# A change to a kernel

A Trainium2 kernel in Tile. Each change is traced through the code before it is run; then its result is given, and at the end why.

## The inputs

From the reference program:

~~~python
D_MODEL = 1024
BATCH = 1
SEQ = 512
DEPTH = 1
A_HEADS = 8
A_KV_HEADS = 2
A_HEAD_DIM = 64
WINDOW = 128
BLOCK = 128
B_HEADS = 8
B_NOPE_DIM = 64
B_ROPE_DIM = 32
B_V_DIM = 64
B_Q_RANK = 768
B_KV_RANK = 256
ROPE_THETA = 10000.0
N_GROUPS = 4
EXPERTS_PER_GROUP = 8
N_EXPERTS = N_GROUPS * EXPERTS_PER_GROUP
EXPERT_FF = 256
TOP_K_IN_GROUP = 2
LN_EPS = 1e-5
RMS_EPS = 1e-6
DEEPNORM_ALPHA = (2 * DEPTH) ** 0.25
DEEPNORM_BETA = (8 * DEPTH) ** -0.25
A_Q_COLS = A_HEADS * A_HEAD_DIM
A_KV_COLS = A_KV_HEADS * A_HEAD_DIM
A_WIDTH = A_HEADS * A_HEAD_DIM
B_WIDTH = B_HEADS * B_V_DIM
MIX_WIDTH = A_WIDTH + B_WIDTH
IN_SPLITS = (A_Q_COLS,
             A_Q_COLS + A_KV_COLS,
             A_Q_COLS + 2 * A_KV_COLS,
             A_Q_COLS + 2 * A_KV_COLS + B_Q_RANK,
             A_Q_COLS + 2 * A_KV_COLS + B_Q_RANK + B_KV_RANK)
IN_COLS = A_Q_COLS + 2 * A_KV_COLS + B_Q_RANK + B_KV_RANK + B_ROPE_DIM
NEG_BIG = -1e30
_drawn_inputs = setup_inputs
def setup_inputs(seed: int = 0) -> dict:
    key = jax.random.key(seed)
    ks = jax.random.split(key, 26)
    L, D = DEPTH, D_MODEL
    f32 = jnp.float32
    def nrm(k, shape, scale):
        return jax.random.normal(k, shape, f32) * scale
    offs = jax.random.randint(ks[1], (BATCH, 1), 0, 4096, dtype=jnp.int32)
    positions = jnp.arange(SEQ, dtype=jnp.int32)[None, :] + offs
    return {
        "x": nrm(ks[0], (BATCH, SEQ, D), 1.0),
        "positions": positions,
        "ln_emb_g": 1.0 + nrm(ks[2], (D,), 0.02),
        "ln_emb_b": nrm(ks[3], (D,), 0.02),
        "w_in": nrm(ks[4], (L, D, IN_COLS), D ** -0.5),
        "a_sink": nrm(ks[5], (L, A_HEADS), 1.0),
        "q_a_norm_g": 1.0 + nrm(ks[6], (L, B_Q_RANK), 0.02),
        "w_q_b": nrm(ks[7], (L, B_Q_RANK, B_HEADS * (B_NOPE_DIM + B_ROPE_DIM)), B_Q_RANK ** -0.5),
        "kv_a_norm_g": 1.0 + nrm(ks[8], (L, B_KV_RANK), 0.02),
        "w_kv_b": nrm(ks[9], (L, B_KV_RANK, B_HEADS * (B_NOPE_DIM + B_V_DIM)), B_KV_RANK ** -0.5),
        "out_norm_a_g": 1.0 + nrm(ks[10], (L, A_WIDTH), 0.02),
        "out_norm_b_g": 1.0 + nrm(ks[11], (L, B_WIDTH), 0.02),
        "w_out": nrm(ks[12], (L, MIX_WIDTH, D), MIX_WIDTH ** -0.5 * DEEPNORM_BETA),
        "ln_attn_g": 1.0 + nrm(ks[13], (L, D), 0.02),
        "ln_attn_b": nrm(ks[14], (L, D), 0.02),
        "w_group": nrm(ks[15], (L, D, N_GROUPS), D ** -0.5),
        "b_group": nrm(ks[16], (L, N_GROUPS), 0.01),
        "w_expert": nrm(ks[17], (L, D, N_EXPERTS), D ** -0.5),
        "b_expert": nrm(ks[18], (L, N_EXPERTS), 0.01),
        "w_gate": nrm(ks[19], (L, N_EXPERTS, D, EXPERT_FF), D ** -0.5),
        "w_up": nrm(ks[20], (L, N_EXPERTS, D, EXPERT_FF), D ** -0.5),
        "w_down": nrm(ks[21], (L, N_EXPERTS, EXPERT_FF, D), EXPERT_FF ** -0.5 * DEEPNORM_BETA),
        "ln_ffn_g": 1.0 + nrm(ks[22], (L, D), 0.02),
        "ln_ffn_b": nrm(ks[23], (L, D), 0.02),
    }
def setup_inputs(seed=0):
    import zlib
    import numpy as np
    out = dict(_drawn_inputs(seed))
    spreads = {}
    factors = {'a_sink': 8.0,
     'q_a_norm_g': 5.322,
     'kv_a_norm_g': 4.053,
     'out_norm_a_g': 42.89,
     'out_norm_b_g': 45.474,
     'b_group': 27.894,
     'b_expert': 8.0,
     'ln_ffn_g': 22.529,
     'ln_ffn_b': 23.212}
    for name, (base, spread) in spreads.items():
        noise = np.random.default_rng([zlib.crc32(name.encode()), seed]).standard_normal(out[name].shape)
        drawn = base * np.exp(spread * noise) if base else spread * noise
        out[name] = __import__('jax').numpy.asarray(drawn.astype(out[name].dtype))
    for name, factor in factors.items():
        out[name] = (out[name] * factor).astype(out[name].dtype)
    return out
~~~

## The kernel

This version passes the check below. Parts that the changes do not touch are left out, as marked.

~~~python
from collections import deque
from contextlib import ExitStack
import numpy as np
import concourse.bass as bass
import concourse.bacc as bacc
import concourse.tile as tile
from concourse.bass import ds
from concourse import mybir
from concourse.bass_utils import run_bass_kernel_spmd
F32 = mybir.dt.float32
F32R = mybir.dt.float32r
BF16 = mybir.dt.bfloat16
I32 = mybir.dt.int32
U32 = mybir.dt.uint32
AF = mybir.ActivationFunctionType
ALU = mybir.AluOpType
AX = mybir.AxisListType
P = 128
S = 512
D = 1024
NT = S // P
NK = D // P
H = 8
NE = 32
FF = 256
CAP = 64
NCOMB = 2
LN_EPS = 1e-5
RMS_EPS = 1e-6
ALPHA = 2.0 ** 0.25
BIG = 1e30
C_ID = 0
C_IOTA = C_ID + 128
C_TOK = C_IOTA + CAP
C_DESC = C_TOK + NT
C_CAPS = C_DESC + NE
C_KEEP = C_CAPS + 7
C_MASK = C_KEEP
C_TRI = C_MASK + 384
C_INVA = C_TRI + 128
C_INVB = C_INVA + 32
C_N = C_INVB + 16
# ... lines 43 to 58 left out
def f32v(ap):
    return ap.bitcast(F32)
def build(tc, A, out, dbg=None):
    nc = tc.nc
    V, SC, PO, PE, SY = nc.vector, nc.scalar, nc.gpsimd, nc.tensor, nc.sync
    top = ExitStack()
    def pool(stack, name, bufs=1, side="left", space=None):
        if space is None:
            return stack.enter_context(tc.tile_pool(name=name, bufs=bufs, side=side, reuse_waits="tile"))
        return stack.enter_context(tc.tile_pool(name=name, bufs=bufs, space=space, reuse_waits="tile"))
    def dump(name, ap):
        if dbg is not None and name in dbg:
            SY.dma_start(out=dbg[name], in_=ap)
    yd = nc.dram_tensor("moe_rows", (2 * S, D), F32, kind="Internal").ap()
    side = deque()
    def tick(width=1):
        for g in list(side)[:width]:
            try:
                next(g)
            except StopIteration:
                side.remove(g)
    with top:
# ... lines 81 to 83 left out
        z = [hp.tile([P, D], F32, name=f"z{t}") for t in range(NT)]
        Mb = [hp.tile([P, NE], BF16, name=f"Mb{t}") for t in range(NT)]
        cnti = hp.tile([P, NE // 2 + 1], I32, name="cnti")
        cmb = [hp.tile([P, NE, 3], F32R, name=f"cmb{t}") for t in range(NT)]
        posm = [hp.tile([P, NE], F32, name=f"posm{t}") for t in range(NT)]
        m1 = pool(top, "m1")
        qall = m1.tile([P, NT, H, P], F32R, name="qall", tag="gu2")
        kall = m1.tile([P, 2, 2, S], F32R, name="kall", tag="dn2")
        vas = ExitStack()
        vap = pool(vas, "va")
        va0 = vap.tile([P, NT, P], F32, name="va0")
# ... lines 95 to 101 left out
        cst = cp.tile([P, C_KEEP], F32, name="cst")
        xs = []
        def load_x(t):
            x_ = lp.tile([P, D], F32, name="xt", bufs=3)
            for i in range(2):
                SY.dma_start(out=x_[:, 512 * i:512 * i + 512], in_=A["x"][0, t * P:(t + 1) * P, 512 * i:512 * i + 512])
            xs.append(x_)
        def bvec(pl, src, n, name):
            t = pl.tile([P, n], F32, name=name)
            SY.dma_start(out=t, in_=src.partition_broadcast(P))
            return t
# ... lines 113 to 116 left out
        def chunk_load(pieces):
            n = sum(w for _, w in pieces)
            hs = []
            for kk in range(2):
                wf = wp.tile([P, 4, 512], F32, name="wf", bufs=2)
# ... lines 122 to 127 left out
                wh = wp.tile([P, 4, 512], F32R, name="wh", bufs=2)
                wl = wp.tile([P, 4, 512], F32R, name="wl", bufs=2)
# ... lines 130 to 132 left out
        ident = cst[:, C_ID:C_ID + P]
# ... lines 134 to 137 left out
        mhalf = cp.tile([P, 4], F32, name="mhalf")
        V.memset(mhalf, -0.5)
        def rsqrt(dst, src, mul, eps, post=None):
            n = dst.shape[-1]
            t = small.tile([P, n], F32, name="rsq_t")
            V.tensor_scalar(t, src, mul, eps, ALU.mult, ALU.add)
            if post is None:
                PO.tensor_tensor(dst, t, mhalf[:, :n], ALU.pow)
            else:
                t2 = small.tile([P, n], F32, name="rsq_t2")
                PO.tensor_tensor(t2, t, mhalf[:, :n], ALU.pow)
                V.tensor_scalar(dst, t2, post, None, ALU.mult)
        def ln_stats(src):
            st = small.tile([P, 2, 6], F32, name="ln_st")
            for i in range(2):
                V.bn_stats(st[:, i, :], src[:, 512 * i:512 * i + 512])
            mv = small.tile([P, 2], F32, name="ln_mv")
            V.bn_aggr(mv, st.rearrange("p a b -> p (a b)"))
            rs = small.tile([P, 1], F32, name="ln_rs")
            rsqrt(rs, mv[:, 1:2], 1.0, LN_EPS)
            return mv, rs
        def layer_norm(src, dst, g, b, tmp, parts=1):
            mv, rs = ln_stats(src)
            w = D // parts
            for i in range(parts):
                sl = slice(w * i, w * i + w)
                V.scalar_tensor_tensor(tmp[:, sl], src[:, sl], mv[:, 0:1], g[:, sl], ALU.subtract, ALU.mult)
                V.scalar_tensor_tensor(dst[:, sl], tmp[:, sl], rs, b[:, sl], ALU.mult, ALU.add)
        def split(src, hi, lo, ev=None):
            SC.copy(hi, src)
            (ev or V).tensor_tensor(lo, src, f32v(hi), ALU.subtract)
        def mm3(ps, ah, al, bh, bl, first, last):
            PE.matmul(ps, ah, bh, start=first, stop=False)
            PE.matmul(ps, ah, bl, start=False, stop=False)
            PE.matmul(ps, al, bh, start=False, stop=last)
        ps = pool(top, "ps", bufs=1, space=bass.MemoryType.PSUM)
        def pmm():
            return ps.tile([P, 512], F32, name="pmm", bufs=2)
        def pwo():
            return ps.tile([P, 512], F32, name="pwo", bufs=2)
        def ptr(dt=F32):
            return ps.tile([P, 512], dt, name="ptr", bufs=2)
        def pac():
            return ps.tile([P, 512], F32, name="pac", bufs=1)
        over = []
        def psd(kind):
            tag = {"sum": "pwo", "turn": "ptr" if over else "psd", "logit": "pac" if over else "psd"}.get(kind, "psd")
            return ps.tile([P, 512], F32, name="psd", tag=tag, bufs=2 if tag in ("ptr", "pwo") else 1)
        flip = [0]
        def pproj():
            flip[0] += 1
            return pwo() if flip[0] % 2 else pmm()
        hth = hpl.tile([P, NK, S], F32R, name="hth")
        htl = hpl.tile([P, NK, S], F32R, name="htl")
        chunks = []
        for t in range(NT):
# ... lines 194 to 197 left out
            tmp = lp.tile([P, D], F32, name="lnt")
# ... lines 199 to 212 left out
        cst2 = tp.tile([P, C_N - C_INVA], F32, name="cst2")
        SY.dma_start(out=cst2, in_=A["cst"][:, C_INVA:])
        posi = tp.tile([P, NT], I32, name="posi")
        SY.dma_start(out=posi, in_=A["positions"][0].rearrange("(t p) -> p t", p=P))
        posf = tp.tile([P, NT], F32, name="posf")
        V.tensor_copy(posf, posi)
        NF = 48
        ang = tp.tile([P, NT, NF], F32, name="ang")
# ... lines 221 to 223 left out
        kf = tp.tile([P, NT, NF], F32, name="kf")
        MAGIC = 12582912.0
# ... lines 226 to 234 left out
        hpi = tp.tile([P, 1], F32, name="hpi")
        V.memset(hpi, float(np.pi / 2))
        sn = tp.tile([P, NT, NF], F32, name="sn")
        cs = tp.tile([P, NT, NF], F32, name="cs")
        SC.activation(sn, ang, AF.Sin)
        V.scalar_tensor_tensor(ang, ang, -1.0, ang, ALU.mult, ALU.max)
        SC.activation(cs, ang, AF.Sin, bias=hpi, scale=-1.0)
        def rope_tab(o, n, mul, nm):
            ct = cqp.tile([P, NT, 2, n], F32, name=f"ct{nm}")
            st = cqp.tile([P, NT, 2, n], F32, name=f"st{nm}")
            for j in range(2):
                V.tensor_scalar(ct[:, :, j, :], cs[:, :, o:o + n], mul, None, ALU.mult)
                V.tensor_scalar(st[:, :, j, :], sn[:, :, o:o + n], mul if j else -mul, None, ALU.mult)
            return ct, st
# ... lines 249 to 251 left out
        def rope(dst, src, tab, t, nh, n, scr, scale=None):
            ct, st = tab
            w = 2 * n
            t1 = scr.tile([P, nh, w], F32, name="rp1")
            t2 = scr.tile([P, nh, w], F32, name="rp2")
# ... lines 257 to 272 left out
        rbias = cp.tile([P, 36], F32, name="rbias")
        SY.dma_start(out=rbias[:, 0:4], in_=A["b_group"][0].partition_broadcast(P))
        SY.dma_start(out=rbias[:, 4:36], in_=A["b_expert"][0].partition_broadcast(P))
        gq = cp.tile([P, 6], F32, name="gq")
        gkv = cp.tile([P, 2], F32, name="gkv")
        goa = cp.tile([P, 4], F32, name="goa")
        gob = cp.tile([P, 4], F32, name="gob")
# ... lines 280 to 283 left out
        identr = cqp.tile([P, P], F32R, name="identr")
        V.tensor_copy(identr, ident)
        zr = tp.tile([P, D], F32, name="zr")
# ... lines 287 to 290 left out
        cth = cqp.tile([P, 8, S], F32R, name="cth")
        ctl = cqp.tile([P, 8, S], F32R, name="ctl")
        ssq = [cqp.tile([P, 4], F32, name=f"ssq{t}") for t in range(NT)]
        rq = [cqp.tile([P, 2], F32, name=f"rq{t}") for t in range(NT)]
        krr = [cqp.tile([P, 32], F32, name=f"krr{t}") for t in range(NT)]
# ... lines 296 to 298 left out
        def chunk(ch):
            n, hs = ch
            for t in range(NT):
                pp = pproj()
                for k in range(NK):
                    wh, wl = hs[k // 4]
                    mm3(pp[:, :n], hth[:, k, t * P:(t + 1) * P], htl[:, k, t * P:(t + 1) * P],
                        wh[:, k % 4, :n], wl[:, k % 4, :n], k == 0, k == NK - 1)
                yield t, pp
        def low_rank(t, pp, kk):
            cq_ = scr.tile([P, 512], F32, name="cqt")
            SC.copy(cq_, pp)
            pt = ptr()
            for k in range(4):
                PE.transpose(pt[:, k * P:(k + 1) * P], cq_[:, k * P:(k + 1) * P], ident)
            o = (slice(None), slice(4 * kk, 4 * kk + 4), slice(t * P, (t + 1) * P))
            split(pt.rearrange("p (a b) -> p a b", a=4), cth[o], ctl[o])
        for t, pp in chunk(chunks[0]):
            jk = scr.tile([P, 512], BF16, name="junk")
            SC.activation(jk, pp, AF.Square, accum_out=ssq[t][:, 0:1])
            low_rank(t, pp, 0)
        for t, pp in chunk(chunk_load([(1280, 512)])):
            for j in range(2):
                jk = scr.tile([P, 512], BF16, name="junk")
# ... lines 323 to 328 left out
        for t, pp in chunk(chunk_load([(1792, 32), (512, 256)])):
            rope(krr[t].unsqueeze(1), pp[:, 0:32].unsqueeze(1), tabb, t, 1, 16, scr)
            kr_ = scr.tile([P, 2, 64], F32, name="kar")
            rope(kr_, pp[:, 32:160].rearrange("p (a b) -> p a b", a=2), tabk, t, 2, 32, scr)
            SC.copy(va0[:, t], pp[:, 160:288])
            k2 = scr.tile([P, 2, 2, 2, 64], F32R, name="ka2")
# ... lines 335 to 345 left out
        for t, pp in chunk(chunk_load([(0, 512)])):
            qr_ = scr.tile([P, H, 64], F32, name="qar")
            rope(qr_, pp.rearrange("p (a b) -> p a b", a=H), tabq, t, H, 32, scr)
            q2 = scr.tile([P, H, 2, 64], F32R, name="qa2")
# ... lines 350 to 360 left out
        kth = bp.tile([96, H, S], F32R, name="kth")
        ktl = bp.tile([96, H, S], F32R, name="ktl")
        qth = bp.tile([96, H, S], F32R, name="qth")
        qtl = bp.tile([96, H, S], F32R, name="qtl")
        vb = [bp.tile([P, H, 64], F32, name=f"vb{t}") for t in range(NT)]
# ... lines 366 to 368 left out
        def wprep(dram, g, nk, c0, n):
            hi = w2.tile([P, 6, 384], F32R, name="w2h", bufs=1)
            lo = w2.tile([P, 6, 384], F32R, name="w2l", bufs=1)
            hi, lo = [x_.rearrange("p a b -> p (a b)")[:, :nk * n]
                      .rearrange("p (a b) -> p a b", a=nk) for x_ in (hi, lo)]
            for k in range(nk):
                wf = w2.tile([P, 512], F32, name="wf2", bufs=3)
                SY.dma_start(out=wf[:, :n], in_=dram[k * P:(k + 1) * P, c0:c0 + n])
                SC.activation(hi[:, k, :], wf[:, :n], AF.Copy, scale=g[:, k:k + 1])
                V.scalar_tensor_tensor(lo[:, k, :], wf[:, :n], g[:, k:k + 1], f32v(hi[:, k, :]),
                                       ALU.mult, ALU.subtract)
            return hi, lo
        def heads(src, hi, lo, c, t):
            pt = ptr()
            for i in range(4):
                PE.transpose(pt[:96, i * P:(i + 1) * P], src[:, i, :], ident)
            o = (slice(None), slice(4 * c, 4 * c + 4), slice(t * P, (t + 1) * P))
            split(pt[:96].rearrange("p (a b) -> p a b", a=4), hi[o], lo[o])
        for c in range(2):
            wh, wl = wprep(A["w_kv_b"][0], gkv, 2, 512 * c, 512)
            for t in range(NT):
                ts_ = slice(t * P, (t + 1) * P)
                kt_ = scr.tile([P, 4, 96], F32, name="ktok")
# ... lines 392 to 401 left out
        for c in range(2):
            wh, wl = wprep(A["w_q_b"][0], gq, 6, 384 * c, 384)
            for t in range(NT):
                ts_ = slice(t * P, (t + 1) * P)
                qt_ = scr.tile([P, 4, 96], F32, name="qtok")
# ... lines 407 to 417 left out
        woh = m2.tile([P, 4, D], F32R, name="wobh", tag="h2h")
        wol = m2.tile([P, 4, D], F32R, name="wobl", tag="gu0")
# ... lines 420 to 423 left out
        va = scr.tile([P, NT, P], F32, name="va", bufs=1)
        PO.tensor_copy(va, va0)
        mask = scr.tile([P, 384], F32, name="mask", bufs=1)
        SY.dma_start(out=mask, in_=A["cst"][:, C_MASK:C_MASK + 384])
        def wout(hi, lo, r0, g, stage):
            for k in range(4):
                wf = stage(k)
                SY.dma_start(out=wf, in_=A["w_out"][0, r0 + k * P:r0 + (k + 1) * P, :])
                SC.activation(hi[:, k, :], wf, AF.Copy, scale=g[:, k:k + 1])
                V.scalar_tensor_tensor(lo[:, k, :], wf, g[:, k:k + 1], f32v(hi[:, k, :]), ALU.mult, ALU.subtract)
            return hi, lo
        def finish(t, po, wo):
            woh, wol = wo
            oh = fin.tile([P, 4, P], F32R, name="aoh", bufs=2)
            ol = fin.tile([P, 4, P], F32R, name="aol", bufs=2)
            split(po.rearrange("p (a b) -> p a b", a=4), oh, ol)
            sq = fin.tile([P, 4, P], F32, name="asq")
            SC.activation(sq.rearrange("p a b -> p (a b)"), po, AF.Square)
            s1 = fin.tile([P, P], F32, name="asum")
            V.tensor_reduce(s1, sq.rearrange("p a b -> p b a"), AX.X, ALU.add)
            yield
            for c in range(2):
                pp = pwo()
                for k in range(4):
                    mm3(pp, oh[:, k, :], ol[:, k, :], woh[:, k, 512 * c:512 * c + 512],
                        wol[:, k, 512 * c:512 * c + 512], k == 0, k == 3)
                    if k == 1:
                        if c == 0:
                            sp = psd("sum")
                            PE.matmul(sp[:, 0:1], s1, iota1[:, 0:1], start=True, stop=True)
                            rr = small.tile([P, 1], F32, name="rr")
# ... lines 455 to 459 left out
        def normed(pr, den, n, eng):
            rc = small.tile([P, 1], F32, name="rc")
            V.reciprocal(rc, den)
            eng.tensor_scalar(pr[:, :n], pr[:, :n], rc, None, ALU.mult)
            return pr
        def scores_b(t, h):
            sp = pmm()
            ts_ = slice(t * P, (t + 1) * P)
            mm3(sp, qth[:, h, ts_], qtl[:, h, ts_], kth[:, h, :], ktl[:, h, :], True, True)
            nm = small.tile([P, 1], F32, name="bnm")
            V.tensor_reduce(nm, sp, AX.X, ALU.max, negate=True)
            pr = scr.tile([P, S + 1], F32, name="pr", bufs=3)
            den = small.tile([P, 1], F32, name="den")
            SC.activation(pr[:, :S], sp, AF.Exp, bias=nm, accum_out=den)
            return normed(pr, den, S, V if h % 2 else PO)
        def scores_a(t, h):
# ... lines 476 to 482 left out
            sm = scr.tile([P, 385], F32, name="sm", bufs=2)
            nm = small.tile([P, 1], F32, name="anm")
# ... lines 485 to 487 left out
            pr = scr.tile([P, S + 1], F32, name="pr", bufs=3)
            den = small.tile([P, 1], F32, name="den")
            SC.activation(pr[:, :nk + 1], sm[:, :nk + 1], AF.Exp, bias=nm, scale=-1.0, accum_out=den)
            return normed(pr, den, nk, V)
        def probs_t(pr, n, ev):
            pt = ptr()
            for k in range(n):
                PE.transpose(pt[:, k * P:(k + 1) * P], pr[:, k * P:(k + 1) * P], ident)
            pT = scr.tile([P, S], F32, name="pT", bufs=3)
            ev(pT[:, :n * P], pt[:, :n * P])
            return pT
        def attend(units, done, hook=lambda i: None, width=lambda i: 1, boost=lambda i: ExitStack(), evs=(SC.copy, V.tensor_copy)):
            prs, pts = {}, {}
            n = len(units)
            for i in range(n + 3):
                with boost(i):
# ... lines 504 to 508 left out
                    if i >= 4 and i % 2 == 0:
# ... lines 510 to 513 left out
                        for k in range(nk):
                            for j, h in enumerate((h0, h1)):
                                PE.matmul(po[64 * j:64 * j + 64, h0 // 2 * P:h0 // 2 * P + P], vfn(k0 + k, h),
                                          pp[j][:, k * P:(k + 1) * P], start=(k == 0), stop=(k == nk - 1))
# ... lines 518 to 521 left out
        wob = wout(woh, wol, 512, gob, lambda k: bp.tile([P, D], F32, name="wfo", bufs=2))
        attend([(t, h, scores_b, lambda k, h: vb[k][:, h, :], 0, NT) for t in range(NT) for h in range(H)],
               lambda t, po: side.append(finish(t, po, wob)))
        bst.close()
        vas.close()
# ... lines 527 to 529 left out
        def src(w, e):
            w = w[0, ds(e, 1)] if not isinstance(e, int) else w[0, e:e + 1]
            return w.rearrange("o (p k) f -> p (o k) f", p=P)
        def load_gu(e, slot):
            gu = pieces[slot][0].tile([P, 2, 8, FF], F32, name=f"w_gu{slot}", tag=f"gu{slot}")
            for k, nm in enumerate(("w_gate", "w_up")):
                SY.dma_start(out=gu[:, k], in_=src(A[nm], e))
            return gu
        def load_dn(e, slot):
            dn = pieces[slot][1].tile([P, 2, D], F32, name=f"w_dn{slot}", tag=f"dn{slot}")
            SY.dma_start(out=dn, in_=src(A["w_down"], e))
            return dn
        def load_pair(e0, slots):
            gu1 = load_gu(e0 + 1, slots[1])
            dn0, dn1 = [load_dn(e0 + i, slots[i]) for i in range(2)]
            gu0 = load_gu(e0, slots[0])
            return (gu0, dn0), (gu1, dn1)
# ... lines 547 to 549 left out
        woah = wop.tile([P, 4, D], F32R, name="woah")
        woal = wop.tile([P, 4, D], F32R, name="woal")
        wf3 = m6.tile([P, 4, D], F32, name="wf3", tag="gu3")
        woa = wout(woah, woal, 0, goa, lambda k: wf3[:, k])
        lngb = m6.tile([P, 2, D], F32, name="lngb", tag="dn3")
        for i, nm in enumerate(("ln_attn_g", "ln_attn_b")):
            SY.dma_start(out=lngb[:, i], in_=A[nm][0].partition_broadcast(P))
        lg2, lb2 = lngb[:, 0], lngb[:, 1]
        wr = rp_.tile([P, NK, 36], F32, name="wr")
        SY.dma_start(out=wr[:, :, 0:4], in_=A["w_group"][0].rearrange("(k p) g -> p k g", p=P))
        SY.dma_start(out=wr[:, :, 4:36], in_=A["w_expert"][0].rearrange("(k p) g -> p k g", p=P))
        trif = rp_.tile([P, P], F32, name="trif")
        SY.dma_start(out=trif, in_=A["cst"][:, C_TRI:C_TRI + P])
        tri = rp_.tile([P, P], BF16, name="tri")
        V.tensor_copy(tri, trif)
        onesb = rp_.tile([P, P], BF16, name="onesb")
        V.memset(onesb, 1.0)
        def rt_(n, nm):
            return rp_.tile([P, n], F32, name=nm, bufs=2)
        def first(vals, n, mx, nm, other=None):
            c_ = rt_(n, f"fc{n}")
            V.scalar_tensor_tensor(c_, vals, mx, desc[:, NE - n:], ALU.is_equal, ALU.mult)
            m_ = rt_(1, f"fm{n}")
            V.tensor_reduce(m_, c_, AX.X, ALU.max)
            o_ = rt_(n, nm)
            if other is None:
                V.tensor_scalar(o_, c_, m_, None, ALU.is_equal)
            else:
                V.tensor_scalar(o_, c_, m_, other, ALU.is_lt, ALU.mult)
            return o_
        h2 = {}
        sel0, wk = [], []
        wait = 3
        def count(t):
            pc = psd("count")
            for u in range(t):
                PE.matmul(pc[:, 0:NE], onesb, Mb[u], start=(u == 0), stop=False)
            PE.matmul(pc[:, 0:NE], tri, Mb[t], start=(t == 0), stop=True)
            V.scalar_tensor_tensor(posm[t], pc[:, 0:NE], 1.0, Mb[t], ALU.add, ALU.mult)
        def finish_a(t, po):
            yield from finish(t, po, woa)
            if t == NT - 1:
                als.close()
                wk.append(pool(top, "work2", bufs=2))
            if t == 0:
                h2["h"] = m2.tile([P, NT, D], F32R, name="h2hi", tag="h2h")
            last = t == NT - 1
            dump(f"za{t}", z[t])
            mv, rs = ln_stats(z[t])
            if last:
                zt, hT = [[wk[0].tile([P, 512], F32, name=nm, tag="xT", bufs=8) for _ in range(2)] for nm in ("zt", "h2T")]
            else:
                zt = rp_.tile([P, 2, 512], F32, name="zt", bufs=1)
                hT = rp_.tile([P, 2, 512], F32, name="h2T", bufs=1)
                zt, hT = [[x_[:, i] for i in range(2)] for x_ in (zt, hT)]
            if t == 0:
                nb = small.tile([P, 1], F32, name="ln_nb")
                V.scalar_tensor_tensor(nb, mv[:, 0:1], -1.0, rs, ALU.mult, ALU.mult)
            for i in range(2):
                sl = slice(512 * i, 512 * i + 512)
                if t == 0:
                    SC.activation(zt[i], z[t][:, sl], AF.Identity, scale=rs, bias=nb)
                    V.tensor_tensor(zt[i], zt[i], lg2[:, sl], ALU.mult)
                    PO.tensor_tensor(zt[i], zt[i], lb2[:, sl], ALU.add)
                else:
                    V.scalar_tensor_tensor(zt[i], z[t][:, sl], mv[:, 0:1], lg2[:, sl], ALU.subtract, ALU.mult)
                    V.scalar_tensor_tensor(zt[i], zt[i], rs, lb2[:, sl], ALU.mult, ALU.add)
            h2l[t] = hp.tile([P, D], F32R, name=f"h2l{t}", tag=f"z{t}")
            for _ in range(wait):
                yield
            for i in range(2):
                pt = psd("turn")
                for k in range(4):
                    PE.transpose(pt[:, k * P:(k + 1) * P], zt[i][:, k * P:(k + 1) * P], ident)
                (V.tensor_copy if last and i else SC.copy)(hT[i], pt)
            for i in range(2):
                sl = slice(512 * i, 512 * i + 512)
                hh = h2["h"][:, t, sl]
                SC.copy(hh, zt[i])
                PO.tensor_tensor(h2l[t][:, sl], zt[i], f32v(hh), ALU.subtract)
            yield
            pl = psd("logit")
            for k in range(NK):
                PE.matmul(pl[:, 0:36], hT[k // 4][:, k % 4 * P:k % 4 * P + P], wr[:, k, :], start=(k == 0), stop=(k == NK - 1))
            lgt = rp_.tile([P, 36], F32, name="lgt", bufs=2)
            V.tensor_tensor(lgt, pl[:, 0:36], rbias, ALU.add)
            yield
            gl, el = lgt[:, 0:4], lgt[:, 4:36]
            gm = rt_(1, "gm")
            V.tensor_reduce(gm, gl, AX.X, ALU.max)
            G = first(gl, 4, gm, "G", -BIG)
            em = rt_(NE, "em")
            V.tensor_tensor(em.rearrange("p (a b) -> p a b", a=4), el.rearrange("p (a b) -> p a b", a=4),
                            G.unsqueeze(2).to_broadcast([P, 4, 8]), ALU.add)
            mm = rt_(8, "mm")
            V.max(mm, em)
            mi = rp_.tile([P, 8], U32, name="mi", bufs=2)
            V.max_index(mi, mm, em)
            mf = rt_(2, "mf")
            V.tensor_scalar(mf, mi[:, 0:2], 1.0, None, ALU.add)
            M1, M2 = rt_(NE, "M1"), rt_(NE, "M2")
            V.tensor_scalar(M1, iota1[:, :NE], mf[:, 0:1], None, ALU.is_equal)
            V.scalar_tensor_tensor(Mb[t], iota1[:, :NE], mf[:, 1:2], M1, ALU.is_equal, ALU.add)
            yield
            if last:
                for u in range(NT):
                    count(u)
# ... lines 657 to 662 left out
            e2 = rt_(1, "e2")
            V.tensor_tensor(e2, mm[:, 1:2], mm[:, 0:1], ALU.subtract)
            SC.activation(e2, e2, AF.Exp)
            dn = rt_(1, "dn")
            V.scalar_tensor_tensor(dn, e2, 1.0, gs_, ALU.add, ALU.mult)
            w2 = rt_(2, "w2")
            V.reciprocal(w2[:, 0:1], dn)
            V.tensor_tensor(w2[:, 1:2], w2[:, 0:1], e2, ALU.mult)
            V.tensor_scalar(M2, iota1[:, :NE], mf[:, 1:2], None, ALU.is_equal)
            V.scalar_tensor_tensor(cmb[t][:, :, 0], M2, 512.0, toks[:, t:t + 1].to_broadcast([P, NE]),
                                   ALU.mult, ALU.add)
            wc = rt_(NE, "wc")
            V.tensor_scalar(wc, M1, w2[:, 0:1], None, ALU.mult)
            V.scalar_tensor_tensor(wc, M2, w2[:, 1:2], wc, ALU.mult, ALU.add)
            V.tensor_copy(cmb[t][:, :, 1], wc)
            V.tensor_tensor(cmb[t][:, :, 2], wc, f32v(cmb[t])[:, :, 1], ALU.subtract)
            if last:
                pn = psd("count")
                for u in range(NT):
                    PE.matmul(pn[:, 0:NE], onesb, Mb[u], start=(u == 0), stop=(u == NT - 1))
                pm_ = rt_(NE // 2, "pm")
                V.tensor_reduce(pm_, pn[:, 0:NE].rearrange("p (a b) -> p a b", b=2), AX.X, ALU.max)
                ge_ = rp_.tile([P, NE // 2, 7], F32, name="pge", bufs=1)
                V.tensor_tensor(ge_, pm_.unsqueeze(2).to_broadcast([P, NE // 2, 7]),
                                caps.unsqueeze(1).to_broadcast([P, NE // 2, 7]), ALU.is_gt)
                cf = rt_(NE // 2 + 1, "cf")
                V.tensor_reduce(cf[:, 0:NE // 2], ge_, AX.X, ALU.add)
                V.tensor_reduce(cf[:, NE // 2:], cf[:, 0:NE // 2], AX.X, ALU.max)
                V.tensor_copy(cnti, cf)
        def select(pos):
            sel = []
            for t in range(NT):
                n = pos[t].shape[-1]
                sl = wk[0].tile([P, 4, CAP], F32R, name="sel", bufs=8)
                V.tensor_tensor(sl[:, :n], pos[t].unsqueeze(2).to_broadcast([P, n, CAP]),
                                iota1.unsqueeze(1).to_broadcast([P, n, CAP]), ALU.is_equal)
                sel.append(sl.rearrange("p a b -> p (a b)")[:, :n * CAP])
            return sel
        def select_two(p):
            return select([posm[t][:, 2 * p:2 * p + 4] for t in range(NT)])
        def gather_first(sel, xT):
            pgs = [ps.tile([P, 2, 4 * CAP], F32, name="pg0", tag=tg, bufs=2) for tg in ("pmm", "pmm", "pwo", "pwo")]
            for ts in (range(NT - 1), (NT - 1,)):
                for j2, pg in enumerate(pgs):
                    for jj in range(2):
                        j = 2 * j2 + jj
                        for t in ts:
                            PE.matmul(pg[:, jj], h2["h"][:, t, j::8], sel[t], start=(t == 0 and jj == 0), stop=False)
                            PE.matmul(pg[:, jj], h2l[t][:, j::8], sel[t], start=False, stop=(t == NT - 1 and jj == 1))
            for j2, pg in enumerate(pgs):
                x_ = wk[0].tile([P, 2, 4 * CAP], F32, name="xT", bufs=8)
                (SC.copy if j2 % 2 else V.tensor_copy)(x_, pg)
                xT.append(x_)
        h2l = {}
        units = []
        for t in range(NT):
            k0, k1 = max(0, t - 1), min(NT, t + 2)
            units += [(t, h, scores_a, lambda k, h: va[:, k, 64 * (h // 4):64 * (h // 4) + 64], k0, k1 - k0)
                      for h in range(H)]
        def hook(i):
            if i == 12:
                h2["w0"] = load_pair(0, (0, 1))
                h2["gu3"] = load_gu(3, 3)
        attend(units, lambda t, po: side.append(finish_a(t, po)), hook, lambda i: 2,
               lambda i: tc.high_priority(200), (SC.copy, SC.copy))
        over.append(1)
        while side:
# ... lines 730 to 734 left out
        m7 = pool(top, "m7", side="right")
        pieces.update({4: (m7, m7), 5: (m5, m5)})
        RING = 6
        def gather(sel, xT):
            n = sel[0].shape[-1]
            for j2 in range(4):
                x_ = wk[0].tile([P, 2, 4 * CAP], F32, name="xT", bufs=8)
                pg = ps.tile([P, 2, 4 * CAP], F32, name="p_g", tag="pmm", bufs=2)
                for jj in range(2):
                    j = 2 * j2 + jj
                    for t in range(NT):
                        PE.matmul(pg[:, jj, :n], h2["h"][:, t, j::8], sel[t], start=(t == 0), stop=False)
                        PE.matmul(pg[:, jj, :n], h2l[t][:, j::8], sel[t], start=False, stop=(t == NT - 1))
                (SC.copy if j2 % 2 else V.tensor_copy)(x_[:, :, :n], pg[:, :, :n])
                xT.append(x_)
                yield
        def places(sel, cm):
            pi = ps.tile([P, 512], F32, name="p_i", tag="psd", bufs=1)
            for t in range(NT):
                PE.matmul(pi[:, 0:6], sel[t], cm[t].rearrange("p a b -> p (a b)"), start=(t == 0), stop=(t == NT - 1))
            pis = wk[0].tile([P, 6], F32, name="pis", bufs=2)
            V.tensor_copy(pis, pi[:, 0:6])
            row = wk[0].tile([P, 1], F32, name="row", bufs=3)
            wsl = wk[0].tile([P, 1], F32, name="wsl", bufs=3)
            for i in range(2):
                hs = slice(64 * i, 64 * i + 64)
                V.tensor_copy(row[hs], pis[hs, 3 * i:3 * i + 1])
                V.tensor_tensor(wsl[hs], pis[hs, 3 * i + 1:3 * i + 2], pis[hs, 3 * i + 2:3 * i + 3], ALU.add)
            return row, wsl
        def rows(row):
            idx = wk[0].tile([P, 1], I32, name="idx", bufs=6)
            tt = wk[0].tile([P, 1], F32, name="idt", bufs=3)
            V.tensor_scalar(tt, row, 0.0, 4096.0, ALU.is_equal, ALU.mult)
            V.scalar_tensor_tensor(idx, row, -1.0, tt, ALU.add, ALU.add)
            return idx
        def hidden(xT, ws, q=0, meanwhile=lambda i: None):
            pg = ps.tile([P, 2, FF], F32, name="p_gu", tag="ptr", bufs=2)
            for j in range(8):
                for i in range(2):
                    PE.matmul(pg[64 * i:64 * i + 64], xT[j // 2][:, j % 2, 64 * (2 * q + i):64 * (2 * q + i) + 64],
                              ws[i][0][:, :, j, :], start=(j == 0), stop=(j == 7))
            hid = wk[0].tile([P, FF], F32, name="hid", bufs=1)
            SC.activation(hid, pg[:, 0, :], AF.Silu)
            V.tensor_tensor(hid, hid, pg[:, 1, :], ALU.mult)
            meanwhile(0)
            pt = ps.tile([P, 4, P], F32, name="p_t", tag="pac", bufs=1)
            for j in range(2):
                PE.transpose(pt[:, j, :], hid[:, j::2], ident)
            hT = wk[0].tile([P, 2, P], F32, name="hidT", bufs=1)
            V.tensor_copy(hT, pt[:, :2])
            meanwhile(1)
            return hT
        def down(hT, ws, put):
            for n in range(2):
                py = ps.tile([P, 512], F32, name="p_y", tag="pwo", bufs=2)
                for j in range(2):
                    for i in range(2):
                        PE.matmul(py[64 * i:64 * i + 64, :], hT[:, j, 64 * i:64 * i + 64],
                                  ws[i][1][:, j, 512 * n:512 * n + 512], start=(j == 0), stop=(j == 1))
                put(slice(512 * n, 512 * n + 512), py)
        def scatter(hT, ws, place, slot):
            y = pieces[slot][0].tile([P, D], F32, name="y", tag=f"gu{slot}")
            row, wsl = place
            idx = rows(row)
            def put(sl, py):
                if sl.start:
                    SC.mul(y[:, sl], py, wsl)
                else:
                    V.tensor_scalar(y[:, sl], py, wsl, None, ALU.mult)
            down(hT, ws, put)
            PO.indirect_dma_start(out=yd, out_offset=bass.IndirectOffsetOnAxis(ap=idx[:, :1], axis=0),
                                  in_=y, in_offset=None, bounds_check=2 * S - 1, oob_is_err=False)
        def slots(p):
            return (2 * p) % RING, (2 * p + 1) % RING
        NP = NE // 2
        ND = NP - NCOMB
        gu2, dn2 = load_gu(2, 2), load_dn(2, 2)
        gu5, dn5 = load_gu(5, 5), load_dn(5, 5)
        dn3 = load_dn(3, 3)
        dn4, gu4 = load_dn(4, 4), load_gu(4, 4)
        ws = {0: h2["w0"], 1: ((gu2, dn2), (h2["gu3"], dn3)), 2: ((gu4, dn4), (gu5, dn5))}
        with tc.manual_schedule(engines={PE.engine, SY.engine}):
            sel, xT = sel0, xT0
            for p in range(ND):
                q = p % 2
                if q == 0:
                    if p:
                        sel, xT = nsel, nxT
                    nsel, nxT = select_two(p + 2), []
                    g = gather(nsel, nxT)
                pl = []
                def meanwhile(i):
                    next(g)
                    if i == 0:
                        pl.append(places([s_[:, P * q:P * q + P] for s_ in sel], [cmb[t][:, 2 * p:2 * p + 2] for t in range(NT)]))
                hT = hidden(xT, ws[p], q, meanwhile)
                scatter(hT, ws[p], pl[0], slots(p)[0])
                if p + 3 < NP:
                    e, (s0, s1) = 2 * p + 6, slots(p + 3)
                    gu1 = load_gu(e + 1, s1)
                    if p:
                        ws[p + 2] = ((load_gu(e - 2, slots(p + 2)[0]), ws[p + 2][0]), ws[p + 2][1])
                    dn0, dn1 = load_dn(e, s0), load_dn(e + 1, s1)
                    ws[p + 3] = (dn0, (gu1, dn1))
            ws[NP - 1] = ((load_gu(NE - 2, slots(NP - 1)[0]), ws[NP - 1][0]), ws[NP - 1][1])
        free = slots(ND - 1)
        nmax = nc.values_load(cnti[0:1, NP:NP + 1], min_val=0, max_val=S // CAP)
        with tc.If(nmax > 0):
            with tc.For_i(0, NP) as p_:
                more = nc.values_load(cnti[0:1, ds(p_, 1)], min_val=0, max_val=S // CAP)
                off = wk[0].tile([P, 1], F32, name="off", bufs=1)
                V.memset(off, 0.0)
                with tc.For_i(0, more) as r_:
                    V.tensor_scalar(off, off, float(CAP), None, ALU.add)
                    pos2, cmb2 = [], []
                    for t in range(NT):
                        a_ = wk[0].tile([P, 2], F32, name=f"pos2{t}", bufs=1)
                        V.tensor_copy(a_, posm[t][:, ds(p_ * 2, 2)])
                        V.tensor_scalar(a_, a_, off, None, ALU.subtract)
                        b_ = wk[0].tile([P, 2, 3], F32R, name=f"cmb2{t}", bufs=1)
                        V.tensor_copy(b_, f32v(cmb[t])[:, ds(p_ * 2, 2)])
                        pos2.append(a_)
                        cmb2.append(b_)
                    sel2 = select(pos2)
                    xT2 = []
                    for _ in gather(sel2, xT2):
                        pass
                    w_ = load_pair(p_ * 2, free)
                    scatter(hidden(xT2, w_), w_, places(sel2, cmb2), free[0])
        def ring(slot, part, shape, dt, nm):
            pl = pieces[slot][0 if part == "gu" else 1]
            return pl.tile(shape, dt, name=nm, tag=f"{part}{slot}")
        top.enter_context(tc.manual_schedule(engines={V.engine, SC.engine, SY.engine, PE.engine, PO.engine}))
        s0, s1 = free
        rows0 = ring(s0, "gu", [P, NT, D], F32, "rows0")
        rows1 = ring(s1, "gu", [P, NT, D], F32, "rows1")
        gb = ring(s0, "dn", [P, 2, D], F32, "gb3")
        for i, nm in enumerate(("ln_ffn_g", "ln_ffn_b")):
            SY.dma_start(out=gb[:, i], in_=A[nm][0].partition_broadcast(P))
        for t in range(NT):
            for k, r in enumerate((rows0, rows1)):
                SY.dma_start(out=r[:, t], in_=yd[S * k + t * P:S * k + (t + 1) * P, :])
        ids = wk[0].tile([P, 4, P], F32R, name="ids", tag="xT", bufs=8)
        idr, iah, ial = [ids[:, i] for i in range(3)]
        V.tensor_copy(idr, ident)
        V.tensor_scalar(iah, ident, ALPHA, None, ALU.mult)
        V.scalar_tensor_tensor(ial, ident, ALPHA, f32v(iah), ALU.mult, ALU.subtract)
        def last_places(p, sel):
            se = [s_[:, P * (p % 2):P * (p % 2) + P] for s_ in sel]
            wsl = places(se, [cmb[t][:, 2 * p:2 * p + 2] for t in range(NT)])[1]
            pt = ps.tile([P, S], F32R, name="p_t", tag="pac", bufs=1)
            for t in range(NT):
                PE.transpose(pt[:, t * P:(t + 1) * P], se[t], idr)
            sT = wk[0].tile([P, S], F32R, name="sT", tag="xT", bufs=8)
            SC.copy(sT, f32v(pt))
            return sT, wsl
        def weighted(p, place, hT, y2):
            wsl = place[1]
            def put(sl, py):
                n = sl.start // 512
                SC.activation(y2[0][n], py, AF.Copy, scale=wsl)
                V.scalar_tensor_tensor(y2[1][n], py, wsl, f32v(y2[0][n]), ALU.mult, ALU.subtract)
            down(hT, ws[p], put)
            return place[0], y2
        def halves(t):
            return [[t[:, k, 512 * n:512 * n + 512] for n in range(2)] for k in range(2)]
        parts = []
        pzs = {}
        tags = {(0, 0): "pmm", (0, 1): "pmm", (1, 0): "psd", (1, 1): "ptr", (2, 0): "ptr", (2, 1): "pac",
                (3, 0): "pwo", (3, 1): "pwo"}
        def pz_res(t, n):
            tg = tags[t, n]
            pzs[t, n] = ps.tile([P, 512], F32, name="pz", tag=tg, bufs=1 if tg in ("psd", "pac") else 2)
            sl = slice(512 * n, 512 * n + 512)
            for k, (a_, b_) in enumerate(((iah, h2["h"][:, t]), (iah, h2l[t]), (ial, h2["h"][:, t]))):
                PE.matmul(pzs[t, n], a_, b_[:, sl], start=(k == 0), stop=False)
        def pz_part(t, n, i, last=False):
            sT, y2 = parts[i]
            for k in range(2):
                PE.matmul(pzs[t, n], sT[:, t * P:(t + 1) * P], y2[k][n], start=False, stop=last and k == 1)
        early = ((0, 0), (0, 1), (1, 0))
        sel, xT = nsel, nxT
        pls = [last_places(ND, sel), last_places(ND + 1, sel)]
        hT = hidden(xT, ws[ND], 0, lambda i: pz_res(*early[i]))
        y2 = ring(slots(ND)[0], "gu", [P, 2, D], F32R, "y2")
        parts.append(weighted(ND, pls[0], hT, halves(y2)))
        def meanwhile(i):
            if i:
                return
            pz_res(*early[2])
            for tn in early:
                pz_part(*tn, 0)
        hT = hidden(xT, ws[ND + 1], 1, meanwhile)
        y2 = ring(slots(ND + 1)[0], "gu", [P, 2, D], F32R, "y2")
        pz_res(1, 1)
        pz_part(1, 1, 0)
        parts.append(weighted(ND + 1, pls[1], hT, halves(y2)))
        for t in range(NT):
            for n in range(2):
                if t == 0:
                    pz_res(2, n)
                    pz_part(2, n, 0)
                if t == 3:
                    pz_res(t, n)
                    pz_part(t, n, 0)
            for n in range(2):
                pz_part(t, n, 1, True)
        for t in range(NT):
            PO.tensor_tensor(rows0[:, t], rows0[:, t], rows1[:, t], ALU.add)
        st = [[small.tile([P, n], F32, name=f"st{t}{i}", bufs=1) for i, n in enumerate((2, 1, 1, 1, 1))] for t in range(NT)]
        for i in range(NT + 2):
            if i < NT:
                sm, nm, sq, rs, nb = st[i]
                for n in range(2):
                    rw = rows0[:, i, 512 * n:512 * n + 512]
                    V.tensor_tensor_reduce(rw, pzs[i, n], rw, 1.0, 0.0, ALU.add, ALU.add, sm[:, n:n + 1])
                V.tensor_scalar(nm, sm[:, 0:1], sm[:, 1:2], -1.0 / D, ALU.add, ALU.mult)
                jk = wk[0].tile([P, D], BF16, name="jk", tag="xT", bufs=8)
                SC.activation(jk, rows0[:, i], AF.Square, bias=nm, accum_out=sq)
            if 1 <= i <= NT:
                t = i - 1
# ... lines 956 to 958 left out
                for n in range(2):
                    sl = slice(512 * n, 512 * n + 512)
                    SC.activation(rows1[:, t, sl], rows0[:, t, sl], AF.Identity, scale=rs, bias=nb)
            if 2 <= i:
                t = i - 2
                for n in range(2):
                    sl = slice(512 * n, 512 * n + 512)
                    V.tensor_tensor(rows1[:, t, sl], rows1[:, t, sl], gb[:, 0, sl], ALU.mult)
                    (V if t == NT - 1 or n else PO).tensor_tensor(rows1[:, t, sl], rows1[:, t, sl], gb[:, 1, sl], ALU.add)
                    SY.dma_start(out=out[0, t * P:(t + 1) * P, sl], in_=rows1[:, t, sl])
_INS = ["x", "positions", "ln_emb_g", "ln_emb_b", "w_in", "a_sink", "q_a_norm_g", "w_q_b", "kv_a_norm_g", "w_kv_b",
        "out_norm_a_g", "out_norm_b_g", "w_out", "ln_attn_g", "ln_attn_b", "w_group", "b_group", "w_expert",
        "b_expert", "w_gate", "w_up", "w_down", "ln_ffn_g", "ln_ffn_b"]
def kernel(**inputs):
    nc = bacc.Bacc("TRN2", target_bir_lowering=False, num_devices=1)
    arrays, aps = {}, {}
    for name in _INS:
        a = np.ascontiguousarray(inputs[name])
        arrays[f"in_{name}"] = a
        aps[name] = nc.dram_tensor(f"in_{name}", a.shape, mybir.dt.from_np(a.dtype), kind="ExternalInput").ap()
    c = shape_constants()
    arrays["cst"] = c
    aps["cst"] = nc.dram_tensor("cst", c.shape, F32, kind="ExternalInput").ap()
    out = nc.dram_tensor("out", (1, S, D), F32, kind="ExternalOutput").ap()
    with tile.TileContext(nc, schedule_with_timeline_sim=True) as tc:
        build(tc, aps, out)
    r = run_bass_kernel_spmd(nc, [arrays], core_ids=[0])
    return r.results[0]["out"]
~~~

## The check

Each version is built for the chip and then run in the instruction-level simulator with its race detector on. The run must end, and the outputs must be finite and agree with the reference within bounds. A version can fail by a data race, a semaphore race, a deadlock, NaN or inf, wrong values, a read of memory that it has not written, or a refusal by the build. The simulator fills memory that was never written with NaN and refuses most reads of bytes that still belong to an earlier tile. Tile gives a tile its slot at its first write; tiles of one tag take their slots in the order in which the code first writes them, while other ready work may be reordered; a deadlock over slots is found when the kernel is built.

## Change 1, to the kernel above

~~~diff
--- before.py
+++ after.py
@@ -813,6 +813,16 @@
         dn3 = load_dn(3, 3)
         dn4, gu4 = load_dn(4, 4), load_gu(4, 4)
         ws = {0: h2["w0"], 1: ((gu2, dn2), (h2["gu3"], dn3)), 2: ((gu4, dn4), (gu5, dn5))}
+        def last_places(p, sel, idr):
+            se = [s_[:, P * (p % 2):P * (p % 2) + P] for s_ in sel]
+            wsl = places(se, [cmb[t][:, 2 * p:2 * p + 2] for t in range(NT)])[1]
+            pt = ps.tile([P, S], F32R, name="p_t", tag="pac", bufs=1)
+            for t in range(NT):
+                PE.transpose(pt[:, t * P:(t + 1) * P], se[t], idr)
+            sT = wk[0].tile([P, S], F32R, name="sT", tag="xT", bufs=8)
+            SC.copy(sT, f32v(pt))
+            return sT, wsl
+        pls = []
         with tc.manual_schedule(engines={PE.engine, SY.engine}):
             sel, xT = sel0, xT0
             for p in range(ND):
@@ -827,6 +837,10 @@
                     next(g)
                     if i == 0:
                         pl.append(places([s_[:, P * q:P * q + P] for s_ in sel], [cmb[t][:, 2 * p:2 * p + 2] for t in range(NT)]))
+                    if i and p == ND - 1:
+                        idr = wk[0].tile([P, P], F32R, name="idr", tag="xT", bufs=8)
+                        V.tensor_copy(idr, ident)
+                        pls.extend(last_places(u, nsel, idr) for u in (ND, ND + 1))
                 hT = hidden(xT, ws[p], q, meanwhile)
                 scatter(hT, ws[p], pl[0], slots(p)[0])
                 if p + 3 < NP:
@@ -874,20 +888,6 @@
         for t in range(NT):
             for k, r in enumerate((rows0, rows1)):
                 SY.dma_start(out=r[:, t], in_=yd[S * k + t * P:S * k + (t + 1) * P, :])
-        ids = wk[0].tile([P, 4, P], F32R, name="ids", tag="xT", bufs=8)
-        idr, iah, ial = [ids[:, i] for i in range(3)]
-        V.tensor_copy(idr, ident)
-        V.tensor_scalar(iah, ident, ALPHA, None, ALU.mult)
-        V.scalar_tensor_tensor(ial, ident, ALPHA, f32v(iah), ALU.mult, ALU.subtract)
-        def last_places(p, sel):
-            se = [s_[:, P * (p % 2):P * (p % 2) + P] for s_ in sel]
-            wsl = places(se, [cmb[t][:, 2 * p:2 * p + 2] for t in range(NT)])[1]
-            pt = ps.tile([P, S], F32R, name="p_t", tag="pac", bufs=1)
-            for t in range(NT):
-                PE.transpose(pt[:, t * P:(t + 1) * P], se[t], idr)
-            sT = wk[0].tile([P, S], F32R, name="sT", tag="xT", bufs=8)
-            SC.copy(sT, f32v(pt))
-            return sT, wsl
         def weighted(p, place, hT, y2):
             wsl = place[1]
             def put(sl, py):
@@ -902,43 +902,40 @@
         pzs = {}
         tags = {(0, 0): "pmm", (0, 1): "pmm", (1, 0): "psd", (1, 1): "ptr", (2, 0): "ptr", (2, 1): "pac",
                 (3, 0): "pwo", (3, 1): "pwo"}
-        def pz_res(t, n):
-            tg = tags[t, n]
-            pzs[t, n] = ps.tile([P, 512], F32, name="pz", tag=tg, bufs=1 if tg in ("psd", "pac") else 2)
-            sl = slice(512 * n, 512 * n + 512)
-            for k, (a_, b_) in enumerate(((iah, h2["h"][:, t]), (iah, h2l[t]), (ial, h2["h"][:, t]))):
-                PE.matmul(pzs[t, n], a_, b_[:, sl], start=(k == 0), stop=False)
-        def pz_part(t, n, i, last=False):
+        def pz_part(t, n, i, first, last):
             sT, y2 = parts[i]
+            if first:
+                tg = tags[t, n]
+                pzs[t, n] = ps.tile([P, 512], F32, name="pz", tag=tg, bufs=1 if tg in ("psd", "pac") else 2)
             for k in range(2):
-                PE.matmul(pzs[t, n], sT[:, t * P:(t + 1) * P], y2[k][n], start=False, stop=last and k == 1)
-        early = ((0, 0), (0, 1), (1, 0))
+                PE.matmul(pzs[t, n], sT[:, t * P:(t + 1) * P], y2[k][n], start=first and k == 0, stop=last and k == 1)
+        def resid(t):
+            for h in (h2["h"][:, t], h2l[t]):
+                V.scalar_tensor_tensor(rows0[:, t], f32v(h), ALPHA, rows0[:, t], ALU.mult, ALU.add)
         sel, xT = nsel, nxT
-        pls = [last_places(ND, sel), last_places(ND + 1, sel)]
-        hT = hidden(xT, ws[ND], 0, lambda i: pz_res(*early[i]))
+        hT = hidden(xT, ws[ND])
         y2 = ring(slots(ND)[0], "gu", [P, 2, D], F32R, "y2")
         parts.append(weighted(ND, pls[0], hT, halves(y2)))
         def meanwhile(i):
-            if i:
-                return
-            pz_res(*early[2])
-            for tn in early:
-                pz_part(*tn, 0)
+            if i == 0:
+                for tn in ((0, 0), (0, 1), (1, 0)):
+                    pz_part(*tn, 0, True, False)
+            else:
+                resid(0)
         hT = hidden(xT, ws[ND + 1], 1, meanwhile)
         y2 = ring(slots(ND + 1)[0], "gu", [P, 2, D], F32R, "y2")
-        pz_res(1, 1)
-        pz_part(1, 1, 0)
+        pz_part(1, 1, 0, True, False)
         parts.append(weighted(ND + 1, pls[1], hT, halves(y2)))
+        for t in range(1, NT):
+            resid(t)
         for t in range(NT):
             for n in range(2):
                 if t == 0:
-                    pz_res(2, n)
-                    pz_part(2, n, 0)
+                    pz_part(2, n, 0, True, False)
                 if t == 3:
-                    pz_res(t, n)
-                    pz_part(t, n, 0)
+                    pz_part(t, n, 0, True, False)
             for n in range(2):
-                pz_part(t, n, 1, True)
+                pz_part(t, n, 1, False, True)
         for t in range(NT):
             PO.tensor_tensor(rows0[:, t], rows0[:, t], rows1[:, t], ALU.add)
         st = [[small.tile([P, n], F32, name=f"st{t}{i}", bufs=1) for i, n in enumerate((2, 1, 1, 1, 1))] for t in range(NT)]
~~~

### Trace

1. The diff, hunk by hunk.
   - Hunk 1 defines `last_places(p, sel, idr)` and `pls` before the main loop. Same body as the old helper: tags `psd`, `pac`, `pis`, `row`, `wsl`, `xT`.
   - Hunk 2, in `meanwhile(1)` at p == ND-1: a new `idr` [P, P] F32R in tag `xT`, then both `last_places` calls on `nsel`.
   - Hunk 3 removes `ids` (`idr`, `iah`, `ial`) and the old helper.
   - Hunk 4 removes `pz_res`. `pz_part` now allocates the PSUM tile and sets `start`. `resid` adds ALPHA times h2 into `rows0` on the Vector engine. The calls are reordered to suit.

2. Names and timing in hunk 2. ND = 16 - 2 = 14, so the branch runs at p = 13, q = 1. `nsel` was set at p = 12 by `select_two(14)`, which reads `posm` columns 28 to 31. `pls.extend(...)` consumes the generator at once, so u = 14 and 15 are emitted there. Slices: 14 % 2 = 0 gives 0:128, 15 % 2 = 1 gives 128:256, and `cmb` columns are 28:30 and 30:32. All were written long before. `g` yields four times and is stepped twice at p = 12 and twice at p = 13, so the fourth `next(g)` succeeds and `nxT` holds four tiles.

3. Tag `xT`, 8 slots, at p = 13. Live are `xT` of pairs 12/13 (4) and `nxT` (4), a total of 8. `idr` is the ninth. Who frees a slot? `hidden` of p = 13 issues all its matmuls over `xT[j // 2]` before `meanwhile(1)`, so all four old tiles release without any later instruction. `idr`, sT14 and sT15 take three of them. PE is in manual order, and its transposes wait only for a Vector copy and for earlier PE matmuls. No cycle arises there.

4. Other tags at p = 13. `wsl` has bufs=3: wsl13 (read later by `scatter`), wsl14 and wsl15, exactly three. wsl11 and wsl12 were read by scatters whose `down` matmuls precede on PE. `row` has the same count. `pac` has one slot: `hidden`'s `pt` is read by `V.tensor_copy(hT, pt[:, :2])` before `meanwhile(1)`, then p_t of 14 is freed by `SC.copy(sT, ...)`, then p_t of 15. `psd` has one slot, freed each time by the `pis` copy. ScalarE and VectorE are not in this manual schedule, so those copies can be issued when ready.

5. The overflow loop is built whatever the counts are, and it sits between the new sT tiles and their readers. Live across it are `nxT` (4, read by `hidden(xT, ws[ND])`) and sT14, sT15 (read by `pz_part`): 6 of 8. `idr` is dead after the transposes, and the last tile of pair 12/13 is dead too, so two slots remain. `gather(sel2, xT2)` creates four `xT` tiles, all in program order before `hidden(xT2, w_)`. Formerly 4 + 4 = 8 fitted exactly. Is this a slot deadlock?

6. Follow it. x_[0] and x_[1] take the two slots. The copy into x_[2] waits. The release it needs is that of x_[0], whose only readers are `hidden`'s j = 0 and 1 matmuls. Those need x_[0], `w_` from `load_pair` (slots 2 and 3, tags gu and dn), and a PSUM tile of tag `ptr`. None of them needs x_[2]. The `with tc.manual_schedule(...)` block over PE has closed, and the full one is entered only after the If. PE work in the loop may therefore be reordered, and `hidden`'s first matmuls may pass the waiting gather.

7. Does PSUM block that order? Gather uses `pmm`, bufs=2: pg0 and pg1 are freed by x_[0] and x_[1], pg2 and pg3 then fill both slots and hold until their copies. `hidden` writes a `ptr` tile, a different bank. After j = 0, 1 the slot of x_[0] is free and x_[2] is written; after j = 2, 3 x_[3] follows; then j = 4 to 7 run. Tag order of first writes is x_[0], x_[1], x_[2], x_[3], kept. A legal order exists, provided the slot comes from a free set rather than a fixed rotation. A fixed rotation would next demand nxT[0]'s slot, which is held until after the loop. The printed code does not settle that rule; this stays the main risk.

8. `wsl` and `sel` in the loop: wsl14 and wsl15 are live, leaving one slot of three, and `places(sel2, cmb2)` needs one. `sel2` needs 4 of 8, and `nsel` is now dead except for nothing later. Both fit.

9. Removed `ids`: are `iah`, `ial` or `idr` read later? `pz_res` was the only user of `iah` and `ial`, and it is gone; `idr` is now a parameter. No dangling name is left.

10. PSUM groups. `start=first and k == 0`: (0,0), (0,1), (1,0) start in `meanwhile(0)` of pair 15; (1,1) after that `hidden`; (2,n) at t = 0; (3,n) at t = 3. Each key starts once with part 0 and gets part 1 with `first=False, last=True`. Each owns a full 512-column bank, so one start cannot clear another's bits. In the Trainium skill's PSUM page, a first matmul with the flag overwrites and later ones add, which is this sequence. Tags: `psd` is free after `places` of 15; (1,1) takes the `ptr` slot of pair 14; (2,0) that of pair 15; (2,1) takes `pac` after the hT copy; (3,n) take `pwo` after the `py` readers.

11. Operands of part 0 in `meanwhile(0)`: sT14 was copied before the loop, and `y2` was written by `weighted(ND, ...)`, emitted before the second `hidden`. Part 1 is appended before its use.

12. `resid(t)`: `f32v(h)` is [P, 1024] in SBUF and so is `rows0[:, t]`; the scalar is an immediate, with fp32 elementwise in place. Both inputs span partitions 0 to 127. The `yd` loads of `rows0` are issued by SY earlier, so Tile's dependency holds the Vector read. Could the in-order Vector queue stall PE for ever? resid(0) waits only on that DMA, which waits on earlier scatters. No PE result is in that chain.

13. Arithmetic: rows0 + ALPHA·(hi + lo) + rows1 + pz equals the old sum, where the identity matmuls supplied ALPHA·h2. PO's add follows all `resid` writes through the tracked `rows0`, and `tensor_tensor_reduce` adds `pzs` afterwards. Each t gets `resid` once: 0, then 1 to 3. The rounding change is fp32-level.

14. Weighing. Steps 8 to 13 leave no fault, and space does not grow. The riskiest new accesses are the sT tiles held across the loop, with two slots for four gather tiles. What closes it is `hidden` reading `xT[j // 2]` in j order, outside any manual schedule, so early tiles release before late ones are needed. If slots rotate, or if the scheduler does not move those matmuls forward, the build would report a deadlock. The forecast is a pass, with deadlock as the only serious alternative.

Verdict before the run: it passes the check (chance of passing: 62 in 100).

### Result

The version deadlocked.

~~~text
DeadlockException: Deadlock detected!
Tile xT_5591 (needed by I-5521, BassTileConditionalBlock from kernel.py::856) is waiting for a slot of tag 'xT' (without tag= or offset=, a tile's tag is its name) of pool 'work2' (bufs=8); only 6 of that tag's slots are held (by sT_5461, sT_5481, xT_5279, xT_5316, xT_5385, xT_5422), but this control-flow block can't start until as many are free as its body uses.
If the tiles on a line above must be live at the same time, raise bufs= for their tag or give some of them another tag.
  line 980, in kernel: with tile.TileContext(nc, schedule_with_timeline_sim=True) as tc:
~~~

## Trying a fix

The message says six of the eight `xT` slots are held when the conditional block wants to start, and the block needs its slots free beforehand. Step 5 counts the same six: `nxT` (four `xT` tiles) and two `sT`, all read after the overflow loop. `gather` in the body uses four, so 6 + 4 exceeds 8. Step 6 lets slots recycle inside the body, which the message rules out. Hunk 1's `sT` with `tag="xT"`, called early by hunk 2, set it off. A repair must keep `sT` elsewhere. Tag `sel` has four slots to spare across the loop: `nsel` ends with the transposes, and `select(pos2)` takes four of eight. Each `sel` slot is 1 KiB per partition, half an `sT`.

~~~diff
--- before.py
+++ after.py
@@ -820,6 +820,7 @@
             for t in range(NT):
                 PE.transpose(pt[:, t * P:(t + 1) * P], se[t], idr)
-            sT = wk[0].tile([P, S], F32R, name="sT", tag="xT", bufs=8)
-            SC.copy(sT, f32v(pt))
+            sT = [wk[0].tile([P, 4 * CAP], F32R, name="sT", tag="sel", bufs=8) for _ in range(2)]
+            for i in range(2):
+                SC.copy(sT[i], f32v(pt)[:, 4 * CAP * i:4 * CAP * (i + 1)])
             return sT, wsl
         pls = []
@@ -909,5 +910,5 @@
                 pzs[t, n] = ps.tile([P, 512], F32, name="pz", tag=tg, bufs=1 if tg in ("psd", "pac") else 2)
             for k in range(2):
-                PE.matmul(pzs[t, n], sT[:, t * P:(t + 1) * P], y2[k][n], start=first and k == 0, stop=last and k == 1)
+                PE.matmul(pzs[t, n], sT[t // 2][:, t % 2 * P:t % 2 * P + P], y2[k][n], start=first and k == 0, stop=last and k == 1)
         def resid(t):
             for h in (h2["h"][:, t], h2l[t]):
~~~

At the block, `xT` holds only the four `nxT` tiles and four are free; `sel` holds four halves of `sT` and four are free. The halves take the slots of pair 12/13's `sel`, last read by `places` of p = 13, so no space is added. The risk is an exact fit: any late release of `nsel` or `idr` would still block, but both end before the loop. `wsl` has one slot left for the body's one. A second hidden fault is possible. Chance of passing: 85 in 100.

The patched version passed the check.

The run confirms the cure for the build and the simulator's values; the patched version was not run on a chip. The early transposes and `resid` stay. The patch costs a second `SC.copy` per pair and leaves exact fits: `xT` 4 + 4, `sel` 4 + 4, `wsl` 2 + 1. That `nsel` and `idr` end before the loop follows from the code, and the message lists no `idr` among the six holders. Two sentences of the try are too strong. Slots do recycle inside a body, as the four `p_g` tiles of `gather` do on the two slots of `pmm`; the message rules out only a start with fewer slots free than the body uses. Nor must a repair move `sT`: the message also offers a larger `bufs`, which was not tried.

## Why change 1 failed

The deciding rule comes from the message: a control-flow block starts only when as many slots of each tag are free as its body uses for its own tiles, so a release inside the body cannot help it begin. Before the change `pls = [last_places(ND, sel), last_places(ND + 1, sel)]` stood after the block, and that order protected these lines: both transposed tiles were first written once the body's slots had come back.

On a chip. The build stops while the instructions are being ordered, so no program exists and nothing reaches a chip.

The trace in hindsight. Step 5 had the numbers right: six held, two free, four wanted. Step 6 then let the body start on two slots and had `hidden`'s j = 0 and 1 matmuls give back x_[0] in time for x_[2]. It also took the closed `manual_schedule` to help, but reordering within the body does not change what the block needs at entry.

Step 7 concluded that "A legal order exists" and hung the risk on a "fixed rotation" of slots, and step 14 repeated both; the message speaks of how many slots are free. Step 14's "space does not grow" holds for the size of the pool, since `bufs` is unchanged, but the slots of tag `xT` held across the block had grown from four to six. Two smaller slips decided nothing: in step 3 the transposes of pair 15 also wait for the `SC.copy` that frees `pac`, and in step 12 the earlier scatters do carry PE results, those of `down`.

The count that was due before the run: the slots held across `with tc.If(nmax > 0):` by tiles that later code reads, plus the slots that the body uses for its own tiles, tag by tag, against `bufs`.

To carry over. When a change makes a tile live across a control-flow block, by an earlier first write or a later last reader, add the slots of that tag held across the block to those that the body uses for its own tiles, and compare the sum with `bufs`. Do not count on releases inside the body to let the block start with fewer slots free.
